# A change to a kernel

A Trainium2 kernel in raw Bass. Each change is traced through the code before it is run; then its result is given, and at the end why.

## The inputs

From the reference program:

~~~python
D_MODEL = 1024
BATCH = 1
SEQ = 512
DEPTH = 1
N_BRANCH = 3
MIX_W = D_MODEL // 2
RWKV_HEAD = 64
RWKV_HEADS = MIX_W // RWKV_HEAD
RWKV_DECAY_RANK = 64
RWKV_A_RANK = 64
RWKV_G_RANK = 128
RWKV_GN_EPS = RWKV_HEAD * 1e-5
S5_GROUP = 16
S5_GROUPS = MIX_W // S5_GROUP
S5_STATE = 64
GLA_HEADS = 4
GLA_DV = MIX_W // GLA_HEADS
GLA_DK = GLA_DV // 2
GLA_GATE_RANK = 16
GLA_GATE_NORM = 16.0
GLA_CHUNK = 64
N_MEM = 256
XA_HEADS = 4
XA_HEAD = D_MODEL // XA_HEADS
D_FF = 2816
CONV_W = 3
NORM_EPS = 1e-6
RWKV_SIZES = (MIX_W, MIX_W, MIX_W, RWKV_DECAY_RANK, RWKV_A_RANK, RWKV_G_RANK)
RWKV_COLS = 3 * MIX_W + RWKV_DECAY_RANK + RWKV_A_RANK + RWKV_G_RANK
S5_COLS = MIX_W
GLA_SIZES = (GLA_HEADS * GLA_DK, GLA_HEADS * GLA_DK, MIX_W, GLA_GATE_RANK, MIX_W)
GLA_COLS = 2 * GLA_HEADS * GLA_DK + 2 * MIX_W + GLA_GATE_RANK
GATE_COLS = N_BRANCH * D_MODEL
IN_SIZES = (RWKV_COLS, S5_COLS, GLA_COLS, GATE_COLS)
N_IN = RWKV_COLS + S5_COLS + GLA_COLS + GATE_COLS
DEPTH_2 = 2
def setup_inputs(seed=0):
    out = dict(first_inputs(seed))
    for name, value in second_inputs(seed + 1).items():
        if name != "x":
            out[name + "_2"] = value
    return out
def setup_inputs(seed=0):
    import zlib
    import numpy as np
    out = dict(_drawn_inputs(seed))
    spreads = {}
    factors = {'rw_w_up': 3.807,
     'rw_a0': 4.933,
     'rw_k_k': 8.0,
     'rw_k_a': 8.0,
     'rw_ln_w': 8.0,
     'rw_ln_b': 8.0,
     's5_a_re': 64.0,
     's5_a_im': 40.856,
     's5_b_re': 58.808,
     's5_b_im': 57.624,
     's5_c_re': 58.96,
     's5_c_im': 57.256,
     's5_log_step': 42.312,
     's5_b_glu': 8.0,
     'gla_norm': 8.0,
     'norm_mem': 8.0,
     'norm_xattn': 8.0,
     'norm_ffn': 3.951,
     'ffn_conv_b': 3.916,
     'ctx_2': 4.053,
     'norm_mix_w_2': 3.673,
     'attn_q_norm_2': 8.0,
     'attn_k_norm_2': 8.0,
     'hgrn_out_norm_2': 6.91,
     'norm_ffn_w_2': 3.218}
    for name, (base, spread) in spreads.items():
        noise = np.random.default_rng([zlib.crc32(name.encode()), seed]).standard_normal(out[name].shape)
        drawn = base * np.exp(spread * noise) if base else spread * noise
        out[name] = __import__('jax').numpy.asarray(drawn.astype(out[name].dtype))
    for name, factor in factors.items():
        out[name] = (out[name] * factor).astype(out[name].dtype)
    return out
~~~

## The kernel

This version passes the check below. Parts that the changes do not touch are left out, as marked.

~~~python
import math
from contextlib import ExitStack, contextmanager
import numpy as np
import concourse.bass as bass
from concourse import mybir
from concourse.alu_op_type import AluOpType as ALU
F32 = mybir.dt.float32
F32R = mybir.dt.float32r
ACT = mybir.ActivationFunctionType
AX = mybir.AxisListType
P = 128
D = 1024
DT = D // P
L = 512
CTX = 256
T = CTX + L
HALF = T // 2
MEM = 256
LAT, CTX_ = slice(CTX, T), slice(0, CTX)
# ... lines 20 to 26 left out
C = 64
SUB = 16
# ... lines 29 to 60 left out
        self.sem, self.base = sem, 0
    def at(self, k, i=None, per=0):
        return self.base + k if i is None else i * per + (self.base + k)
# ... lines 64 to 67 left out
        self.eng, self.sem, self.n, self.i, self.per = eng, count.sem, count.base, None, 0
    def tick(self):
        self.n += 1
        return 1
    def now(self):
        return self.n if self.i is None else self.i * self.per + self.n
# ... lines 74 to 83 left out
        self.nc, self.dram, self.out, self.upto = nc, dram, out, upto
# ... lines 85 to 94 left out
        self.tiles = 0
    def sb(self, name, shape, ctx=None, dtype=F32):
        self.made[name] = self.made.get(name, 0) + 1
        if self.made[name] > 1:
            name += f"_{self.made[name]}"
        return (ctx or self.ctx).enter_context(self.nc.sbuf_tensor(name, shape, dtype))
    def count(self, name):
        if name not in self.counts:
            self.counts[name] = Count(self.ctx.enter_context(self.nc.semaphore(name)))
        return self.counts[name]
    def vec(self, name, t=0, w=1):
        return self.V[:, VCOL[name] + t:VCOL[name] + t + w]
# ... lines 107 to 110 left out
    def stage(self):
        ends = {}
        with self.nc.Block() as block:
            yield block, ends
        for name, k in ends.items():
            self.count(name).base += k
    def engine(self, eng, name, ends):
        return Steps(eng, self.count(name))
# ... lines 119 to 121 left out
def program(nc, dram, out, park, upto=99):
    k = Kernel(nc, dram, out, upto)
    k.park = park
# ... lines 125 to 130 left out
    k.X = k.sb("residual", [P, DT, T])
# ... lines 132 to 140 left out
        c.base = 8
    k.dve_steps = k.count("vector_steps")
# ... lines 143 to 158 left out
        def _(sp):
            sp.dma_start(k.out, k.X[:, :, LAT]).then_inc(stored.sem, 16)
            sp.wait_ge(stored.sem, 16)
# ... lines 162 to 166 left out
    def at(self, t, cols, rows=slice(0, P)):
        c = slice(cols.start - self.first, cols.stop - self.first)
        return self.hi[rows, t, c], self.lo[rows, t, c]
# ... lines 170 to 185 left out
        before = sum(1 for x in lay.owner[:n % lay.per_slot + 1] if x == name) + (n // lay.per_slot) * len(mine)
        return lay.k.emptied[name].sem, self.value(lay.k.emptied[name].base, len(mine), before)
class Layer:
    def __init__(self, k, section, nslots, tiles, nparts, on, split=False):
        self.k, self.tiles, self.nparts, self.split = k, tiles, nparts, split
# ... lines 191 to 221 left out
    def load_ahead(self, sp, keep_free=0):
# ... lines 223 to 236 left out
def linear(k, section, parts, evac, nslots=None, kt=DT, tiles=4, on="vector", per=1, beside=None, more=None,
           weights_move=False, keep_free=0):
    on = [on] * tiles if isinstance(on, str) else on
# ... lines 240 to 268 left out
        def made(count, place, n=1):
# ... lines 270 to 280 left out
            def _(sp):
                lay.load_ahead(sp, keep_free)
# ... lines 283 to 338 left out
def norm(k, src, n, cols, gain, dst, scale=None, shift=None, ones="ones", scalefree=False):
# ... lines 340 to 345 left out
        sq = k.sb("squares", [P, 2, 512], s)
# ... lines 347 to 371 left out
            def _(pe):
                for t in range(n):
                    pe.wait_ge(squared.sem, squared.at(t + 1))
                    pe.matmul(k.PS[4][:, 0:w], k.const("ones"), sq[:, t % 2, 0:w],
                              start=(t == 0), stop=(t == n - 1)).then_inc(summed.sem, 1)
# ... lines 377 to 408 left out
    e.eng.activation(out, mean, ACT.Ln, scale=scale, bias=eps[0:out.shape[0], :]).then_inc(e.sem, e.tick())
    e.eng.wait_ge(e.sem, e.now())
    e.eng.activation(out, out, ACT.Exp, scale=-0.5).then_inc(e.sem, e.tick())
# ... lines 412 to 414 left out
    X = k.X
# ... lines 416 to 428 left out
        def _(v):
            v.sem_inc(k.emptied["vector"].sem, 8)
            v.sem_inc(k.emptied["scalar"].sem, 8)
            for x, eps in k.eps.items():
                v.memset(eps[:], x)
# ... lines 434 to 464 left out
        def _(v):
            e = k.engine(v, "vector_steps", ends)
            for t in range(n):
                v.tensor_copy(k.X[:, t, CTX:T], src[:, t, :]).then_inc(e.sem, e.tick())
                v.wait_ge(e.sem, e.now())
            ends["vector_steps"] = n
def residual_linear(k, section, rhs, kt=DT, tiles=4):
# ... lines 472 to 475 left out
    linear(k, section, [rhs], add, kt=kt, tiles=tiles)
def at(buf, t, a=None, b=None):
    a = 0 if a is None else a
    b = buf.shape[2] if b is None else b
    if isinstance(t, int):
        return buf[:, t, a:b]
    return buf[:, bass.ds(t, 1), a:b].rearrange("p a n -> p (a n)")
# ... lines 483 to 489 left out
        T1 = k.sb("gated", [P, L], s)
# ... lines 491 to 517 left out
                def _(v):
                    e = k.engine(v, "vector_steps", ends)
                    v.tensor_scalar(OM[:], k.vec("mu", 0, 16), -1.0, 1.0, ALU.mult, ALU.add).then_inc(e.sem, e.tick())
                    v.wait_ge(e.sem, e.now())
                    ends["vector_steps"] = 1
# ... lines 523 to 538 left out
def rwkv_gates(k, PR, A, G, KK, LD, GKD, CW):
    squashed, made, taken = k.count("squashed"), k.count("products_ready"), k.count("operands_ready")
    fetched, cleared = k.count("small_weights_loaded"), k.count("window_cleared")
    with ExitStack() as s:
        WS = k.sb("rw_up", [P, 2, MIX], s)
        LOW = k.sb("rw_low", [P, 2, L], s)
        N = k.sb("rw_norms", [P, MT, L], s)
        with k.stage() as (block, ends):
            @block.sync
            def _(sp):
                sp.dma_start(WS[:], k.dram["rw_up"]).then_inc(fetched.sem, 16)
                for n in range(2):
                    ada_load(k, sp, n)
            @block.gpsimd
            def _(g):
                e = k.engine(g, "gpsimd_steps", ends)
                g.memset(CW[:], 0.0).then_inc(e.sem, e.tick())
                g.wait_ge(e.sem, e.now())
                g.sem_inc(cleared.sem, 1)
                ends["gpsimd_steps"] = 1
# ... lines 559 to 633 left out
def rwkv_chunks(k, PR, B, KK, LX, Y, CW):
    products, operands, exps, read = (k.count(x) for x in ("products_ready", "operands_ready", "exps_ready", "exps_used"))
    NH = 4
    with ExitStack() as s:
        def buf(name):
            return k.sb("rwc_" + name, [P, NH, C], s)
        EL, EX, EN, BI, V = (buf(x) for x in ("el", "ex", "en", "bi", "v"))
        BT, KT, VT = (buf(x) for x in ("b_tok", "k_tok", "v_tok"))
        N, NT, F32T, F64T, M2T, A1T, A2T = (buf(x) for x in ("n", "nt", "f32t", "f64t", "m2t", "a1t", "a2t"))
        INV, Z = buf("inv"), buf("z")
        N2, N2T, INVT, FW, R, U = EN, BI, V, N, NT, EN
        EE = k.sb("rwc_end", [P, NH, 1], s)
# ... lines 646 to 664 left out
            def _(sp):
                for n in range(2, ADA_GROUPS):
                    sp.wait_ge(ada_used.sem, ada_used.at(n))
                    ada_load(k, sp, n)
                sp.wait_ge(ada_used.sem, ada_used.at(ADA_GROUPS + 1))
                k.load_slot(sp, k.place["gates0"] + 1)
# ... lines 671 to 896 left out
            def _(a):
                e = k.engine(a, "scalar_steps", ends)
                for t in range(MT):
                    a.wait_ge(products.sem, products.at(SUMS.index((2, t)) + 1))
                    inverse_root(e, B[:, t % 2, 1, :], k.PS[4 * (t % 2) + 2][:], 1.0 / 64, k.eps[GN_EPS])
                    a.sem_inc(rooted.sem, 1)
                ends["scalar_steps"] = 2 * MT
# ... lines 904 to 907 left out
        def keep(e, t, part, ps, at_):
            e.eng.activation(at(U, t), ps[:], ACT.Copy).then_inc(e.sem, e.tick())
            e.eng.wait_ge(e.sem, e.now())
# ... lines 911 to 913 left out
        S = k.sb("s5_gate", [P, MT, L], s)
# ... lines 915 to 920 left out
            def _(v):
                e = k.engine(v, "vector_steps", ends)
                v.tensor_tensor(Y[:], Y[:], S[:], ALU.mult).then_inc(e.sem, e.tick())
                v.wait_ge(e.sem, e.now())
                ends["vector_steps"] = 1
# ... lines 926 to 942 left out
    fetched, done, ready = k.count("small_weights_loaded"), k.count("squashed"), k.count("operands_ready")
    with k.stage() as (block, ends):
        @block.sync
        def _(sp):
            sp.dma_start(SB[:], k.dram["s5b"]).then_inc(fetched.sem, 16)
            sp.dma_start(SC[:], k.dram["s5c"]).then_inc(fetched.sem, 16)
            sp.dma_start(IOTA[:], k.dram["iota"]).then_inc(fetched.sem, 16)
# ... lines 950 to 1012 left out
        ends.update(small_weights_loaded=48, squashed=2, operands_ready=1)
# ... lines 1014 to 1116 left out
        ends.update(turns_ready=ST, angles_ready=ST, tables_ready=ST, drive_used=ST, products_ready=ST, operands_ready=ST,
                    exps_ready=ST, exps_used=MT)
# ... lines 1119 to 1123 left out
        def keep(e, t, part, ps, at_):
            e.eng.activation(at(PG, t), ps[:], ACT.Copy).then_inc(e.sem, e.tick())
            e.eng.wait_ge(e.sem, e.now())
# ... lines 1127 to 1131 left out
    fetched, made, out, back = (k.count(x) for x in ("small_weights_loaded", "products_ready", "squashed", "operands_ready"))
# ... lines 1133 to 1137 left out
            def _(sp):
                sp.dma_start(WG[:], k.dram["gk_up"]).then_inc(fetched.sem, 16)
            @block.tensor
            def _(pe):
                pe.wait_ge(fetched.sem, fetched.at(16))
                for t in range(2):
                    mm = pe.matmul(k.PS[t][:], WG[0:16, t * P:t * P + P], GKD[0:16, :])
                mm.then_inc(made.sem, 1)
# ... lines 1146 to 1175 left out
def gla_chunks(k, PG, GB, OT):
# ... lines 1177 to 1179 left out
    with ExitStack() as s:
        EB, EI, EL = (k.sb("glc_" + n, [P, 2, 2, C], s) for n in ("eb", "ei", "el"))
        DF, KT, AT = (k.sb("glc_" + n, [P, 2, C], s) for n in ("left", "k_tok", "at"))
        V, EE = k.sb("glc_v", [P, 2, 4, C], s), k.sb("glc_end", [P, 2, 2, 1], s)
        VT, S = k.sb("glc_v_tok", [P, 2, P], s), k.sb("glc_state", [P, 2, P], s)
# ... lines 1185 to 1294 left out
        SQ = k.sb("glo_squares", [P, 4, L], s)
# ... lines 1296 to 1310 left out
            def _(pe):
                pe.wait_ge(squared.sem, squared.at(1))
                for h in range(4):
                    pe.matmul(k.PS[h][:], k.const("ones"), SQ[:, h, :]).then_inc(summed.sem, 1)
# ... lines 1315 to 1325 left out
    X = k.X
# ... lines 1327 to 1336 left out
                def _(sp):
                    sp.dma_start(MN[:], k.dram["mem"]).then_inc(loaded.sem, 16)
                    sp.wait_ge(loaded.sem, loaded.at(16))
# ... lines 1340 to 1364 left out
    def __init__(self, parts, partition_start=0):
# ... lines 1366 to 1369 left out
def attention(k, jobs, scale):
# ... lines 1371 to 1384 left out
    with ExitStack() as s:
# ... lines 1386 to 1390 left out
        with k.stage() as (block, ends):
# ... lines 1392 to 1511 left out
            def _(a):
                e = k.engine(a, "scalar_steps", ends)
                def exponentials(u):
# ... lines 1515 to 1524 left out
                def keep(u):
# ... lines 1526 to 1543 left out
def conv_ffn(k):
    X = k.X
    squashed = k.count("squashed")
# ... lines 1547 to 1586 left out
def second_block(k):
    s = k.arena2
    X = k.X
# ... lines 1590 to 1593 left out
    def normed(dst, layer, which, with_ctx=True):
        for c, cols in ((1, LAT), (0, CTX_)):
            if c or with_ctx:
# ... lines 1597 to 1608 stand in the diff
    def swiglu_latent(up, down, layer):
        with ExitStack() as s1:
# ... lines 1611 to 1657 left out
    with ExitStack() as s1:
        OH = k.sb("hgrn_out", [P, DT, L], s1)
        with ExitStack() as s2:
            H = Split(k, "normed", T, s2)
            normed(H.at, 1, 0)
# ... lines 1663 to 1669 stand in the diff
    with k.stage() as (block, ends):
        @block.sync
        def _(sp):
            sp.wait_ge(k.count("context_loaded").sem, 16)
# ... lines 1674 to 1685 left out
def gqa(k, H, project):
    with ExitStack() as s:
        Q = k.sb("gq_queries", [P, DT, T], s)
        V = k.sb("gq_values", [P, T // P, 256], s)
        KH, KL = (k.sb("gq_keys_" + x, [P, 4, T], s, F32R) for x in ("high", "low"))
# ... lines 1691 to 1693 left out
        def keep(buf):
            def run(e, t, part, ps, at_):
                a, b = (CTX, T) if part == 0 else (0, CTX)
                e.eng.activation(at(buf, t, a, b), ps[:, 0:b - a], ACT.Copy).then_inc(e.sem, e.tick())
                e.eng.wait_ge(e.sem, e.now())
            return run
# ... lines 1700 to 1706 left out
        tiles = [(K[:, t, :], "k_norm") for t in range(2)] + [(Q[:, t, :], "q_norm") for t in range(DT)]
# ... lines 1708 to 1711 left out
def pair_attention(k, Q, KH, KL, V, H, scale):
# ... lines 1713 to 1721 left out
        k.count(x) for x in ("scores_ready", "maximum_ready", "exps_ready", "sums_inverted", "probs_ready", "probs_turned",
                             "turned_kept_scalar", "turned_kept_vector", "group_multiplied",
                             "output_high_taken", "products_taken"))
    rounded, parted = k.count("queries_rounded"), k.count("queries_parted")
    with ExitStack() as s:
        QS = k.sb("pa_queries", [P, 2, 2, L], s, F32R)
# ... lines 1728 to 1851 left out
            def _(g):
                for u in range(n_units):
                    x = slice(u % 4, u % 4 + 1)
                    probs = PB[:, u % 3, 0:of(u)[6]]
                    g.wait_ge(inverted.sem, inverted.at(u + 1))
                    g.tensor_scalar(probs, probs, RS[:, x], 1.0, ALU.mult, ALU.mult).then_inc(normed.sem, 1)
# ... lines 1858 to 1887 left out
                def high(j):
                    t, cols, keys = pairs[j]
                    a.wait_ge(multiplied.sem, multiplied.at(last_group[j] + 1))
                    a.activation(H.at(t, cols)[0], k.PS[6 + j % 2][:, 0:cols.stop - cols.start],
                                 ACT.Copy).then_inc(high_taken.sem, 1)
# ... lines 1893 to 1913 left out
def heads_norm_rope(k, tiles, KH, KL):
# ... lines 1915 to 1918 left out
    with ExitStack() as s:
        SQ = k.sb("hn_squares", [P, 2, 2, T // 2], s)
# ... lines 1921 to 1923 left out
        fetched = k.count("small_weights_loaded")
        with k.stage() as (block, ends):
            @block.sync
            def _(sp):
                sp.dma_start(ROPE[:], k.dram["rope"]).then_inc(fetched.sem, 16)
            ends["small_weights_loaded"] = 16
            def halves(x):
                return x.rearrange("p (a n) -> p a n", a=2)
# ... lines 1932 to 2018 left out
def hgrn(k, H, OH):
    C2 = 2 * C
    NCH, NHALF = T // C2, T // C
    LCH, LHALF = L // C2, L // C
    NS = C // SUB
    heads = DT
    g0 = k.place["hgrn"]
    assert g0 == k.used
    names = ("weights_rounded", "weights_split", "projected", "projections_kept", "f_ready", "log_ready", "left_ready",
# ... lines 2028 to 2035 stand in the diff
    USES = [("v_tok", 0, 0, "scalar"), ("v_tok", 0, 1, "scalar"), ("scores", 0, 0, "vector"),
            ("k_tok", 0, 0, "vector"), ("k_tok", 0, 1, "vector"), ("scores", 1, 0, "vector"),
            ("k_tok", 1, 0, "vector"), ("k_tok", 1, 1, "vector"), ("update", 0, 0, "vector"), ("update", 0, 1, "vector"),
            ("update", 1, 0, "vector"), ("update", 1, 1, "vector"), ("out", 0, 0, "vector"), ("norm", 0, 0, "scalar")]
# ... lines 2040 to 2047 left out
    def full(h, key):
        return n["bank_filled"].sem, n["bank_filled"].at(use(h, key) + 1)
    def bank(h, key):
        return k.PS[4 + use(h, key) % 4]
    def halves(x):
        return x.rearrange("p (c n) -> p c n", n=C)
    with ExitStack() as s:
        def sb(name, shape, dtype=F32):
            return k.sb("hg_" + name, shape, s, dtype)
# ... lines 2057 to 2065 stand in the diff
        VS = sb("v", [P, T])
        QD, QF = sb("q_sub", [P, 2, L]), sb("q_full", [P, 2, L])
        KH = sb("k_half", [P, 2, LCH, C])
        EE, EC = sb("half_ends", [P, 2, NHALF]), sb("chunk_ends", [P, 2, NCH])
# ... lines 2070 to 2121 stand in the diff
            return x[:, j % 3]
# ... lines 2123 to 2135 stand in the diff
                def low(wt):
                    if wt >= NT * heads:
# ... lines 2138 to 2141 left out
                    g.tensor_tensor(out, tile_weights(wt), hi.bitcast(F32), ALU.subtract).then_inc(n["weights_split"].sem, 1)
                def add(h):
                    g.wait_ge(n["weights_split"].sem, n["weights_split"].at(min(NT * (h + 1) + 3, NT * heads)))
# ... lines 2145 to 2161 left out
            def _(pe):
                def project(h, first, last):
# ... lines 2164 to 2171 left out
                            pe.wait_ge(n["projections_kept"].sem, n["projections_kept"].at(a - 3))
# ... lines 2173 to 2180 left out
                        mm.then_inc(n["projected"].sem, 1)
# ... lines 2182 to 2189 left out
                    pe.wait_ge(n["projections_kept"].sem, n["projections_kept"].at(NA * h + 7))
# ... lines 2191 to 2196 left out
                    pe.wait_ge(n["keys_scaled"].sem, n["keys_scaled"].at(2 * h + d + 1))
                    pe.wait_ge(n["queries_scaled"].sem, n["queries_scaled"].at(2 * h + d + 1))
# ... lines 2199 to 2214 left out
                def update(h, d):
# ... lines 2216 to 2222 left out
                def out(h):
                    pe.wait_ge(n["scores_added"].sem, n["scores_added"].at(h + 1))
                    pe.wait_ge(*cleared(use(h, ("update", 1, 1))))
                    ps = fill(h, ("out", 0, 0))
                    for c in range(LCH):
                        t = slice(c * C2, c * C2 + C2)
                        pe.matmul(ps[:, t], VT[:, NCH - LCH + c, :], AT[:, c, :], start=True, stop=False)
                        pe.matmul(ps[:, t], SS[:, 0, c, :], QF[:, 0, t], start=False, stop=False)
                        mm = pe.matmul(ps[:, t], SS[:, 1, LCH - 1 - c, :], QF[:, 1, t], start=False, stop=True)
                    filled(mm)
                def norm_sum(h):
                    pe.wait_ge(n["head_squared"].sem, n["head_squared"].at(h + 1))
# ... lines 2235 to 2245 stand in the diff
                    project(h + 1, 3, 4)
                    update(h, 1)
                    project(h + 1, 4, 5)
# ... lines 2249 to 2253 left out
            def _(a):
                e = k.engine(a, "scalar_steps", ends)
                def high(wt):
# ... lines 2257 to 2265 left out
                        a.wait_ge(n["projected"].sem, n["projected"].at(NA * hp + last + 1))
                    a.activation(WH[:, wt % 2, :].rearrange("p (a n) -> p a n", n=P), tile_weights(wt),
                                 ACT.Copy).then_inc(n["weights_rounded"].sem, 1)
                def keep(h, first, last):
                    if h >= heads:
                        return
                    for x in range(first, last):
                        j, part = ACCS[x]
                        c = cols_of[part]
# ... lines 2275 to 2283 stand in the diff
                            a.activation(VS[:, c], ps, ACT.Copy).then_inc(n["projections_kept"].sem, 1)
                        else:
                            if h:
                                a.wait_ge(n["queries_scaled"].sem, n["queries_scaled"].at(2 * h))
                            a.activation(QS, ps, ACT.Copy).then_inc(n["projections_kept"].sem, 1)
                def logs(h):
                    if h >= heads:
# ... lines 2291 to 2314 stand in the diff
                        ps = bank(h, ("v_tok", 0, b))[:, 0:(c1 - c0) * P].rearrange("p (c n) -> p c n", n=P)
                        a.activation(VT[:, c0:c1, :], ps, ACT.Copy).then_inc(n["cleared_by_scalar"].sem, 1)
                def root_log(h):
                    a.wait_ge(*full(h, ("norm", 0, 0)))
                    a.activation(SQ[:], bank(h, ("norm", 0, 0)), ACT.Ln, scale=1.0 / P,
                                 bias=k.eps[NORM_EPS][:]).then_inc(n["cleared_by_scalar"].sem, 1)
                def root(h):
# ... lines 2322 to 2362 stand in the diff
                    v.wait_ge(n["projections_kept"].sem, n["projections_kept"].at(NA * h + 5))
                    v.tensor_scalar(FS[:], FS[:], ONE_LB[:, h:h + 1], LB[:, h:h + 1], ALU.mult, ALU.add).then_inc(e.sem, e.tick())
                    v.wait_ge(e.sem, e.now())
                    v.tensor_scalar(KS[:], FS[:], -1.0, 1.0, ALU.mult, ALU.add).then_inc(e.sem, e.tick())
                    v.wait_ge(e.sem, e.now())
                    v.sem_inc(n["f_ready"].sem, 1)
                def lefts(h):
# ... lines 2370 to 2376 left out
                    for d in range(2):
                        every = halves(FS[:, d, :])
                        lat = every[:, NHALF - LHALF:, :]
                        q4 = QD[:, d, :].rearrange("p (c b n) -> p c b n", b=NS, n=SUB)
                        l4 = lat.rearrange("p c (b n) -> p c b n", n=SUB)
                        if d == 0:
                            v.tensor_copy(q4[:, :, 0, :], l4[:, :, 0, :]).then_inc(e.sem, e.tick())
                            t(q4[:, :, 1:, :], l4[:, :, 1:, :], l4[:, :, 0:NS - 1, SUB - 1:SUB].to_broadcast(
                                [P, LHALF, NS - 1, SUB]), ALU.subtract).then_inc(e.sem, e.tick())
                        else:
                            v.tensor_copy(q4[:, :, NS - 1, :], l4[:, :, NS - 1, :]).then_inc(e.sem, e.tick())
                            t(q4[:, :, 0:NS - 1, :], l4[:, :, 0:NS - 1, :], l4[:, :, 1:, 0:1].to_broadcast(
                                [P, LHALF, NS - 1, SUB]), ALU.subtract).then_inc(e.sem, e.tick())
                        for b in (range(1, NS) if d == 0 else range(NS - 1)):
                            w = slice(0, SUB * (b + 1)) if d == 0 else slice(SUB * b, C)
                            x = SUB * b - 1 if d == 0 else SUB * (b + 1)
                            t(KI[:, d, :, b, w], lat[:, :, x:x + 1].to_broadcast([P, LHALF, w.stop - w.start]),
                              lat[:, :, w], ALU.subtract).then_inc(e.sem, e.tick())
                        x = C - 1 if d == 0 else 0
                        t(halves(KE[:, d, :]), every[:, :, x:x + 1].to_broadcast([P, NHALF, C]), every,
# ... lines 2397 to 2435 stand in the diff
                    ps = bank(h, ("scores", d, 0)).rearrange("p (c n) -> p c n", n=C2)
                    own, other = slice(d * C, d * C + C), slice((1 - d) * C, (1 - d) * C + C)
                    tri = TRI[own, 0:C2].rearrange("p (a n) -> p a n", a=1).to_broadcast([C, LCH, C2])
                    rest = TRI[other, C2:C2 + C].rearrange("p (a n) -> p a n", a=1).to_broadcast([C, LCH, C])
                    t(AT[own], ps[own], tri, ALU.mult).then_inc(e.sem, e.tick())
                    t(A2[other, :, other], ps[other, :, other], rest, ALU.mult).then_inc(e.sem, e.tick())
# ... lines 2442 to 2459 left out
                            v.tensor_scalar(SS[:, d, 0, :], bank(h, ("update", d, 0))[:, 0:P], EC[:, d, c:c + 1], None,
                                            ALU.mult).then_inc(e.sem, e.tick())
# ... lines 2462 to 2468 left out
                def take(h):
                    v.wait_ge(*full(h, ("out", 0, 0)))
                    v.tensor_copy(OH[:, h, :], bank(h, ("out", 0, 0))).then_inc(e.sem, e.tick())
                    v.wait_ge(e.sem, e.now())
                    v.sem_inc(n["cleared_by_vector"].sem, 1)
                    t(SQ[:], OH[:, h, :], OH[:, h, :], ALU.mult).then_inc(n["head_squared"].sem, 1)
                def finish(h):
# ... lines 2476 to 2489 stand in the diff
                    states(h, 1)
# ... lines 2491 to 2498 stand in the diff
                        projections_kept=NA * heads, f_ready=heads, log_ready=heads, left_ready=2 * heads,
# ... lines 2500 to 2506 stand in the diff
    p = np.arange(P)[:, None]
    j = np.arange(P)[None, :]
# ... lines 2509 to 2545 left out
def slots(w, tiles, n=None):
    kt = w.shape[0] // P
    n = n or w.shape[1] // (tiles * P)
    return np.ascontiguousarray(w.reshape(kt, P, n, tiles * P).transpose(2, 1, 0, 3).reshape(n, P, -1))
def lay_out(i):
    a = {n: np.asarray(v) for n, v in i.items()}
    d = {}
    vec = {"norm_mix": columns(a["norm_mix"]), "mu": columns(a["rw_mu"], 16)}
# ... lines 2554 to 2559 left out
        vec[n] = columns(a[m])
# ... lines 2561 to 2568 left out
    vec["q_norm"] = columns(np.tile(a["attn_q_norm_2"].reshape(-1), 2))
    vec["k_norm"] = columns(np.tile(a["attn_k_norm_2"].reshape(-1), 2))
# ... lines 2571 to 2579 left out
    q, kk, v, gkd, go, gates = (w[:, :256], w[:, 256:512], w[:, 512:1024], w[:, 1024:1040], w[:, 1040:1552],
# ... lines 2581 to 2595 left out
    heads = np.concatenate([np.arange(64) + 64 * ((2 * (t // 4) + p) * 4 + t % 4) for t in range(8) for p in range(2)])
    qkv = a["attn_w_qkv_2"][0]
    d["q2"], d["k2"], d["v2"] = slots(qkv[:, :D][:, heads], 4), slots(qkv[:, D:D + 256], 2), slots(qkv[:, D + 256:], 2)
    d["wo2"] = slots(a["attn_w_o_2"][0][heads], 4)
# ... lines 2600 to 2606 stand in the diff
    d["rw_up"] = np.stack([np.concatenate([a["rw_w_up"][0], a["rw_a_up"][0]]), a["rw_g_up"][0]], axis=1)
    gk = np.zeros((P, 256), np.float32)
# ... lines 2609 to 2621 left out
def kernel(**inputs):
# ... lines 2623 to 2626 left out
    dram = {n: nc.dram_tensor("in_" + n, v.shape, F32, kind="ExternalInput").ap() for n, v in arrays.items()}
    out = nc.dram_tensor("out", (P, DT, L), F32, kind="ExternalOutput").ap()
    park = nc.dram_tensor("park", (P, DT, L), F32, kind="Internal").ap()
# ... lines 2630 to 2632 left out
~~~

## The check

Each version is built for the chip and then run in the instruction-level simulator with its race detector on. The run must end, and the outputs must be finite and agree with the reference within bounds. A version can fail by a data race, a semaphore race, a deadlock, NaN or inf, wrong values, a read of memory that it has not written, or a refusal by the build. The simulator fills memory that was never written with NaN and refuses most reads of bytes that still belong to an earlier tile.

## Change 1, to the kernel above

~~~diff
--- before.py
+++ after.py
@@ -1597,12 +1597,14 @@
                 norm(k, lambda t: X[:, t, cols], DT, (0, cols.stop - cols.start),
                      lambda t: GN[:, 2 * layer + which, t, c:c + 1], lambda t: dst(t, cols),
                      shift=lambda t: MOD[:, 48 * layer + 24 * which + t, c:c + 1])
-    def gated(section, rhs, layer, which, parts, kt=DT, tiles=4):
+    def gated(section, rhs, layer, which, parts, kt=DT, tiles=4, back=None):
         def add(e, t, part, ps, at_):
             x = at(X, t, CTX, T) if part == 0 else at(X, t, 0, CTX)
             row = t + (48 * layer + 24 * which + 16)
             g = (MOD[:, row, 1 - part:2 - part] if isinstance(t, int)
                  else MOD[:, bass.ds(row, 1), 1 - part:2 - part].rearrange("p a n -> p (a n)"))
+            if back is not None:
+                e.eng.wait_ge(*back)
             e.eng.scalar_tensor_tensor(x, ps[:, 0:x.shape[-1]], g, x, ALU.mult, ALU.add).then_inc(e.sem, e.tick())
             e.eng.wait_ge(e.sem, e.now())
         linear(k, section, [rhs(LAT), rhs(CTX_)][:parts], add, kt=kt, tiles=tiles)
@@ -1663,7 +1665,8 @@
             hgrn(k, H, OH)
         if k.upto == 22:
             return debug_copy(k, OH, DT)
-        gated("wo3", lambda c: lambda kk: OH[:, kk, :], 1, 0, 1)
+        parked = k.count("residual_parked")
+        gated("wo3", lambda c: lambda kk: OH[:, kk, :], 1, 0, 1, back=(parked.sem, parked.at(16)))
     swiglu_latent("ffn_up3", "ffn_down3", 1)
     norm(k, lambda t: X[:, t, LAT], DT, (0, L), lambda t: k.vec("final2", t), lambda t: X[:, t, LAT])
 def modulation(k, MOD, GN):
@@ -2028,8 +2031,8 @@
              "left_exp", "keys_scaled", "queries_scaled", "scores_masked", "scores_added", "states_ready",
              "bank_filled", "cleared_by_vector", "cleared_by_scalar", "head_squared", "head_rooted", "head_finished", "residual_parked")
     n = {x: k.count(x) for x in names}
-    GATE, FORWARD, BACKWARD, VALUE, QUERY = range(5)
-    ACCS = [(GATE, 0), (FORWARD, 0), (FORWARD, 1), (BACKWARD, 0), (BACKWARD, 1), (VALUE, 0), (VALUE, 1), (QUERY, 0)]
+    FORWARD, BACKWARD, GATE, VALUE, QUERY = range(5)
+    ACCS = [(FORWARD, 0), (FORWARD, 1), (BACKWARD, 0), (BACKWARD, 1), (GATE, 0), (VALUE, 0), (VALUE, 1), (QUERY, 0)]
     NA, NT = len(ACCS), 5
     cols_of = (LAT, CTX_)
     ORDER = ((0, 1, 2, 3, 4), (1, 0, 5, 4, 3))
@@ -2057,9 +2060,8 @@
         XF = k.X[:].rearrange("p t n -> p (t n)")
         KI = XF[:, 0:2 * LHALF * NS * C].rearrange("p (d c b n) -> p d c b n", d=2, c=LHALF, b=NS)
         x0 = 2 * LHALF * NS * C
-        GS = XF[:, x0:x0 + 2 * L].rearrange("p (a n) -> p a n", a=2)
-        QS = XF[:, x0 + 2 * L:x0 + 3 * L]
-        QH = XF[:, x0 + 3 * L:x0 + 4 * L].rearrange("p (d c n) -> p d c n", d=2, c=LCH)
+        GS = XF[:, x0:x0 + 3 * L].rearrange("p (a n) -> p a n", a=3)
+        QS = XF[:, x0 + 3 * L:x0 + 4 * L]
         LB, ONE_LB, LT = sb("lb", [P, DT]), sb("one_less_lb", [P, DT]), sb("lb_t", [P, 3, DT])
         WH, WL = (sb("weights_" + x, [P, 2, DT * P], F32R) for x in ("high", "low"))
         FS, KS, KE = (sb(x, [P, 2, T]) for x in ("decay", "k", "k_end"))
@@ -2070,52 +2072,11 @@
         KT, VT = sb("k_tok", [P, 2, 5, P]), sb("v_tok", [P, NCH, P])
         AT = sb("scores", [P, LCH, C2])
         SS = sb("states", [P, 2, LCH, P])
-        SQ = sb("sq", [P, L])
+        SQ, A2 = sb("sq", [P, L]), sb("scores_rest", [P, LCH, C2])
+        QH = sb("q_half", [P, 2, LCH, C])
         TRI = sb("triangles", [P, C2 + C])
         fetched = k.count("small_weights_loaded")
-        A2 = SQ[:].rearrange("p (c n) -> p c n", c=LCH)
         done, back = k.count("squashed"), k.count("operands_ready")
-        with k.stage() as (block, ends):
-            @block.sync
-            def _(sp):
-                sp.dma_start(TRI[:], k.dram["tri"]).then_inc(fetched.sem, 16)
-                sp.dma_start(k.park, k.X[:, :, LAT]).then_inc(n["residual_parked"].sem, 16)
-                sp.wait_ge(n["residual_parked"].sem, n["residual_parked"].at(16))
-                sp.wait_ge(fetched.sem, fetched.at(16))
-                ends["small_weights_loaded"] = 16
-            @block.vector
-            def _(v):
-                e = k.engine(v, "vector_steps", ends)
-                l0, l1 = k.vec("lb0", 0, DT), k.vec("lb1", 0, DT)
-                v.tensor_tensor(LT[:, 0, :], l0, l1, ALU.max).then_inc(e.sem, e.tick())
-                v.wait_ge(e.sem, e.now())
-                v.tensor_tensor(LT[:, 1, :], l0, LT[:, 0, :], ALU.subtract).then_inc(e.sem, e.tick())
-                v.wait_ge(e.sem, e.now())
-                v.tensor_tensor(LT[:, 2, :], l1, LT[:, 0, :], ALU.subtract).then_inc(e.sem, e.tick())
-                v.wait_ge(e.sem, e.now())
-                v.sem_inc(back.sem, 1)
-                v.wait_ge(done.sem, done.at(1))
-                v.tensor_tensor(LT[:, 1, :], LT[:, 1, :], LT[:, 2, :], ALU.add).then_inc(e.sem, e.tick())
-                v.wait_ge(e.sem, e.now())
-                v.reciprocal(LT[:, 1, :], LT[:, 1, :]).then_inc(e.sem, e.tick())
-                v.wait_ge(e.sem, e.now())
-                v.tensor_tensor(LB[:], LT[:, 2, :], LT[:, 1, :], ALU.mult).then_inc(e.sem, e.tick())
-                v.wait_ge(e.sem, e.now())
-                v.tensor_scalar(ONE_LB[:], LB[:], -1.0, 1.0, ALU.mult, ALU.add).then_inc(e.sem, e.tick())
-                v.wait_ge(e.sem, e.now())
-                v.wait_ge(n["residual_parked"].sem, n["residual_parked"].at(16))
-                v.memset(KI[:], 0.0).then_inc(e.sem, e.tick())
-                v.wait_ge(e.sem, e.now())
-                ends["vector_steps"] = e.n - k.dve_steps.base
-            @block.scalar
-            def _(a):
-                e = k.engine(a, "scalar_steps", ends)
-                a.wait_ge(back.sem, back.at(1))
-                a.activation(LT[:, 1:3, :], LT[:, 1:3, :], ACT.Exp).then_inc(e.sem, e.tick())
-                a.wait_ge(e.sem, e.now())
-                a.sem_inc(done.sem, 1)
-                ends["scalar_steps"] = 1
-            ends.update(squashed=1, operands_ready=1)
         def tile_weights(wt):
             h, j = divmod(wt, NT)
             x = k.ring[:, (g0 + 2 * h + j // 3) % 2, 0:3 * DT * P].rearrange("p (a j n) -> p j a n", j=3, n=P)
@@ -2123,13 +2084,14 @@
         with k.stage() as (block, ends):
             @block.sync
             def _(sp):
+                sp.dma_start(k.park, k.X[:, :, LAT]).then_inc(n["residual_parked"].sem, 16)
+                sp.dma_start(TRI[:], k.dram["tri"]).then_inc(fetched.sem, 16)
                 for h in range(heads):
                     for x, last in enumerate((3, NT)):
                         sp.wait_ge(n["weights_split"].sem, n["weights_split"].at(NT * h + last))
                         k.load_slot(sp, g0 + 2 * h + x + 2)
                 sp.wait_ge(n["head_finished"].sem, n["head_finished"].at(heads))
                 sp.dma_start(k.X[:, :, LAT], k.park).then_inc(n["residual_parked"].sem, 16)
-                sp.wait_ge(n["residual_parked"].sem, n["residual_parked"].at(32))
             @block.gpsimd
             def _(g):
                 e = k.engine(g, "gpsimd_steps", ends)
@@ -2235,11 +2197,11 @@
                     filled(pe.matmul(fill(h, ("norm", 0, 0)), k.const("ones"), SQ[:]))
                 project(0, 0, NA)
                 for h in range(heads):
-                    project(h + 1, 0, 1)
+                    project(h + 1, 0, 2)
                     turn_values(h)
                     scores(h, 0)
                     turn_keys(h, 0)
-                    project(h + 1, 1, 3)
+                    project(h + 1, 2, 3)
                     scores(h, 1)
                     turn_keys(h, 1)
                     update(h, 0)
@@ -2275,9 +2237,11 @@
                         a.wait_ge(n["projected"].sem, n["projected"].at(NA * h + x + 1))
                         ps = k.PS[(NA * h + x) % 4][:, 0:c.stop - c.start]
                         if j == GATE:
-                            if h >= 2:
-                                a.wait_ge(n["head_finished"].sem, n["head_finished"].at(h - 1))
-                            a.activation(GS[:, h % 2, :], ps, ACT.Sigmoid).then_inc(n["projections_kept"].sem, 1)
+                            if h == 0:
+                                a.wait_ge(n["residual_parked"].sem, n["residual_parked"].at(16))
+                            if h >= 3:
+                                a.wait_ge(n["head_finished"].sem, n["head_finished"].at(h - 2))
+                            a.activation(GS[:, h % 3, :], ps, ACT.Sigmoid).then_inc(n["projections_kept"].sem, 1)
                         elif j in (FORWARD, BACKWARD):
                             a.activation(FS[:, j - FORWARD, c], ps, ACT.Sigmoid).then_inc(n["projections_kept"].sem, 1)
                         elif j == VALUE:
@@ -2291,24 +2255,25 @@
                         return
                     a.wait_ge(n["f_ready"].sem, n["f_ready"].at(h + 1))
                     a.activation(FS[:], FS[:], ACT.Ln).then_inc(n["log_ready"].sem, 1)
-                def exponentials(h):
+                def exponentials(h, d):
                     if h >= heads:
                         return
-                    for d in range(2):
-                        a.wait_ge(n["left_ready"].sem, n["left_ready"].at(2 * h + d + 1))
-                        lat = halves(FS[:, d, :])[:, NHALF - LHALF:, :]
-                        for b in range(NS):
-                            w = slice(0, SUB * (b + 1)) if d == 0 else slice(SUB * b, C)
-                            if b == (0 if d == 0 else NS - 1):
-                                a.activation(KI[:, d, :, b, w], lat[:, :, w], ACT.Exp, scale=-1.0).then_inc(e.sem, e.tick())
-                            else:
-                                a.activation(KI[:, d, :, b, w], KI[:, d, :, b, w], ACT.Exp).then_inc(e.sem, e.tick())
-                        a.activation(KE[:, d, :], KE[:, d, :], ACT.Exp).then_inc(e.sem, e.tick())
-                        a.activation(EE[:, d, :], halves(FS[:, d, :])[:, :, C - 1 if d == 0 else 0], ACT.Exp).then_inc(e.sem, e.tick())
-                        a.activation(QD[:, d, :], QD[:, d, :], ACT.Exp).then_inc(e.sem, e.tick())
-                        a.activation(QF[:, d, :], FS[:, d, LAT], ACT.Exp).then_inc(e.sem, e.tick())
-                        a.wait_ge(e.sem, e.now())
-                        a.sem_inc(n["left_exp"].sem, 1)
+                    if h and d == 0:
+                        a.wait_ge(*full(h - 1, ("out", 0, 0)))
+                    a.wait_ge(n["left_ready"].sem, n["left_ready"].at(2 * h + d + 1))
+                    lat = halves(FS[:, d, :])[:, NHALF - LHALF:, :]
+                    for b in range(NS):
+                        w = slice(0, SUB * (b + 1)) if d == 0 else slice(SUB * b, C)
+                        if b == (0 if d == 0 else NS - 1):
+                            a.activation(KI[:, d, :, b, w], lat[:, :, w], ACT.Exp, scale=-1.0).then_inc(e.sem, e.tick())
+                        else:
+                            a.activation(KI[:, d, :, b, w], KI[:, d, :, b, w], ACT.Exp).then_inc(e.sem, e.tick())
+                    a.activation(KE[:, d, :], KE[:, d, :], ACT.Exp).then_inc(e.sem, e.tick())
+                    a.activation(EE[:, d, :], halves(FS[:, d, :])[:, :, C - 1 if d == 0 else 0], ACT.Exp).then_inc(e.sem, e.tick())
+                    a.activation(QD[:, d, :], QD[:, d, :], ACT.Exp).then_inc(e.sem, e.tick())
+                    a.activation(QF[:, d, :], FS[:, d, LAT], ACT.Exp).then_inc(e.sem, e.tick())
+                    a.wait_ge(e.sem, e.now())
+                    a.sem_inc(n["left_exp"].sem, 1)
                 def keep_values(h):
                     for b, (c0, c1) in enumerate(((0, 4), (4, NCH))):
                         a.wait_ge(*full(h, ("v_tok", 0, b)))
@@ -2322,41 +2287,56 @@
                     a.wait_ge(*cleared(use(h, ("norm", 0, 0))))
                     a.activation(SQ[:], SQ[:], ACT.Exp, scale=-0.5).then_inc(n["head_rooted"].sem, 1)
                 high(0)
+                a.wait_ge(back.sem, back.at(1))
+                a.activation(LT[:, 1:3, :], LT[:, 1:3, :], ACT.Exp).then_inc(done.sem, 1)
                 high(1)
-                keep(0, 0, 1)
-                high(2)
-                keep(0, 1, 3)
-                high(3)
-                keep(0, 3, 5)
-                high(4)
-                logs(0)
-                keep(0, 5, 7)
-                high(NT)
-                exponentials(0)
-                keep(0, 7, 8)
-                high(NT + 1)
-                for h in range(heads):
-                    w = NT * (h + 1)
-                    keep(h + 1, 0, 1)
+                for h in range(heads + 1):
+                    w = NT * h
+                    keep(h, 0, 2)
                     high(w + 2)
-                    keep_values(h)
-                    keep(h + 1, 1, 3)
+                    if h:
+                        keep_values(h - 1)
+                    keep(h, 2, 4)
                     high(w + 3)
-                    keep(h + 1, 3, 5)
+                    keep(h, 4, 5)
                     high(w + 4)
-                    logs(h + 1)
-                    keep(h + 1, 5, 7)
+                    logs(h)
+                    keep(h, 5, 7)
                     high(w + NT)
-                    root_log(h)
-                    exponentials(h + 1)
-                    root(h)
-                    keep(h + 1, 7, 8)
+                    exponentials(h, 0)
+                    keep(h, 7, 8)
                     high(w + NT + 1)
+                    exponentials(h, 1)
+                    if h:
+                        root_log(h - 1)
+                        root(h - 1)
                 ends["scalar_steps"] = e.n - k.act_steps.base
             @block.vector
             def _(v):
                 e = k.engine(v, "vector_steps", ends)
                 t = v.tensor_tensor
+                def lower_bounds():
+                    l0, l1 = k.vec("lb0", 0, DT), k.vec("lb1", 0, DT)
+                    t(LT[:, 0, :], l0, l1, ALU.max).then_inc(e.sem, e.tick())
+                    v.wait_ge(e.sem, e.now())
+                    t(LT[:, 1, :], l0, LT[:, 0, :], ALU.subtract).then_inc(e.sem, e.tick())
+                    v.wait_ge(e.sem, e.now())
+                    t(LT[:, 2, :], l1, LT[:, 0, :], ALU.subtract).then_inc(e.sem, e.tick())
+                    v.wait_ge(e.sem, e.now())
+                    v.sem_inc(back.sem, 1)
+                    v.wait_ge(done.sem, done.at(1))
+                    t(LT[:, 1, :], LT[:, 1, :], LT[:, 2, :], ALU.add).then_inc(e.sem, e.tick())
+                    v.wait_ge(e.sem, e.now())
+                    v.reciprocal(LT[:, 1, :], LT[:, 1, :]).then_inc(e.sem, e.tick())
+                    v.wait_ge(e.sem, e.now())
+                    t(LB[:], LT[:, 2, :], LT[:, 1, :], ALU.mult).then_inc(e.sem, e.tick())
+                    v.wait_ge(e.sem, e.now())
+                    v.tensor_scalar(ONE_LB[:], LB[:], -1.0, 1.0, ALU.mult, ALU.add).then_inc(e.sem, e.tick())
+                    v.wait_ge(e.sem, e.now())
+                def clear_keys():
+                    v.wait_ge(n["residual_parked"].sem, n["residual_parked"].at(16))
+                    v.memset(KI[:], 0.0).then_inc(e.sem, e.tick())
+                    v.wait_ge(e.sem, e.now())
                 def decays(h):
                     if h >= heads:
                         return
@@ -2397,39 +2377,39 @@
                           ALU.subtract).then_inc(e.sem, e.tick())
                         v.wait_ge(e.sem, e.now())
                         v.sem_inc(n["left_ready"].sem, 1)
-                def scale_keys(h):
+                def scale_keys(h, d):
                     if h >= heads:
                         return
-                    for d in range(2):
-                        v.wait_ge(n["left_exp"].sem, n["left_exp"].at(2 * h + d + 1))
-                        kc = halves(KS[:, d, :])
-                        for b in range(NS):
-                            w = slice(0, SUB * (b + 1)) if d == 0 else slice(SUB * b, C)
-                            t(KI[:, d, :, b, w], kc[:, NHALF - LHALF:, w], KI[:, d, :, b, w], ALU.mult).then_inc(e.sem, e.tick())
-                        t(KE[:, d, :], KS[:, d, :], KE[:, d, :], ALU.mult).then_inc(e.sem, e.tick())
-                        t(EC[:, d, :], EE[:, d, 0::2], EE[:, d, 1::2], ALU.mult).then_inc(e.sem, e.tick())
-                        v.wait_ge(e.sem, e.now())
-                        ke = KE[:, d, :].rearrange("p (c x n) -> p c x n", x=2, n=C)
-                        ee = EE[:, d, :].rearrange("p (c x) -> p c x", x=2)
-                        v.tensor_copy(KH[:, d], ke[:, NCH - LCH:, d, :]).then_inc(e.sem, e.tick())
-                        v.wait_ge(e.sem, e.now())
-                        t(ke[:, :, d, :], ke[:, :, d, :], ee[:, :, 1 - d:2 - d].to_broadcast([P, NCH, C]),
-                          ALU.mult).then_inc(e.sem, e.tick())
-                        v.wait_ge(e.sem, e.now())
-                        v.sem_inc(n["keys_scaled"].sem, 1)
-                def scale_queries(h):
+                    v.wait_ge(n["left_exp"].sem, n["left_exp"].at(2 * h + d + 1))
+                    kc = halves(KS[:, d, :])
+                    for b in range(NS):
+                        w = slice(0, SUB * (b + 1)) if d == 0 else slice(SUB * b, C)
+                        t(KI[:, d, :, b, w], kc[:, NHALF - LHALF:, w], KI[:, d, :, b, w], ALU.mult).then_inc(e.sem, e.tick())
+                    t(KE[:, d, :], KS[:, d, :], KE[:, d, :], ALU.mult).then_inc(e.sem, e.tick())
+                    t(EC[:, d, :], EE[:, d, 0::2], EE[:, d, 1::2], ALU.mult).then_inc(e.sem, e.tick())
+                    v.wait_ge(e.sem, e.now())
+                    ke = KE[:, d, :].rearrange("p (c x n) -> p c x n", x=2, n=C)
+                    ee = EE[:, d, :].rearrange("p (c x) -> p c x", x=2)
+                    v.tensor_copy(KH[:, d], ke[:, NCH - LCH:, d, :]).then_inc(e.sem, e.tick())
+                    v.wait_ge(e.sem, e.now())
+                    t(ke[:, :, d, :], ke[:, :, d, :], ee[:, :, 1 - d:2 - d].to_broadcast([P, NCH, C]),
+                      ALU.mult).then_inc(e.sem, e.tick())
+                    v.wait_ge(e.sem, e.now())
+                    v.sem_inc(n["keys_scaled"].sem, 1)
+                def scale_queries(h, d):
+                    if h >= heads:
+                        return
                     v.wait_ge(n["projections_kept"].sem, n["projections_kept"].at(NA * h + NA))
-                    for d in range(2):
-                        t(QD[:, d, :], QS, QD[:, d, :], ALU.mult).then_inc(e.sem, e.tick())
-                        t(QF[:, d, :], QS, QF[:, d, :], ALU.mult).then_inc(e.sem, e.tick())
-                        v.wait_ge(e.sem, e.now())
-                        qf = QF[:, d, :].rearrange("p (c x n) -> p c x n", x=2, n=C)
-                        ee = EE[:, d, NHALF - LHALF:].rearrange("p (c x) -> p c x", x=2)
-                        v.tensor_copy(QH[:, d], qf[:, :, 1 - d, :]).then_inc(e.sem, e.tick())
-                        v.wait_ge(e.sem, e.now())
-                        v.sem_inc(n["queries_scaled"].sem, 1)
-                        t(qf[:, :, 1 - d, :], qf[:, :, 1 - d, :], ee[:, :, d:d + 1].to_broadcast([P, LCH, C]),
-                          ALU.mult).then_inc(e.sem, e.tick())
+                    t(QD[:, d, :], QS, QD[:, d, :], ALU.mult).then_inc(e.sem, e.tick())
+                    t(QF[:, d, :], QS, QF[:, d, :], ALU.mult).then_inc(e.sem, e.tick())
+                    v.wait_ge(e.sem, e.now())
+                    qf = QF[:, d, :].rearrange("p (c x n) -> p c x n", x=2, n=C)
+                    ee = EE[:, d, NHALF - LHALF:].rearrange("p (c x) -> p c x", x=2)
+                    v.tensor_copy(QH[:, d], qf[:, :, 1 - d, :]).then_inc(e.sem, e.tick())
+                    v.wait_ge(e.sem, e.now())
+                    v.sem_inc(n["queries_scaled"].sem, 1)
+                    t(qf[:, :, 1 - d, :], qf[:, :, 1 - d, :], ee[:, :, d:d + 1].to_broadcast([P, LCH, C]),
+                      ALU.mult).then_inc(e.sem, e.tick())
                     v.wait_ge(e.sem, e.now())
                 def mask(h, d):
                     v.wait_ge(*full(h, ("scores", d, 0)))
@@ -2476,14 +2456,21 @@
                     v.wait_ge(n["head_rooted"].sem, n["head_rooted"].at(h + 1))
                     v.scalar_tensor_tensor(OH[:, h, :], OH[:, h, :], k.vec("out_norm", h), SQ[:], ALU.mult, ALU.mult).then_inc(e.sem, e.tick())
                     v.wait_ge(e.sem, e.now())
-                    t(OH[:, h, :], OH[:, h, :], GS[:, h % 2, :], ALU.mult).then_inc(n["head_finished"].sem, 1)
+                    t(OH[:, h, :], OH[:, h, :], GS[:, h % 3, :], ALU.mult).then_inc(n["head_finished"].sem, 1)
+                lower_bounds()
+                clear_keys()
                 decays(0)
                 lefts(0)
-                scale_keys(0)
+                scale_keys(0, 0)
+                scale_queries(0, 0)
+                v.wait_ge(fetched.sem, fetched.at(16))
                 for h in range(heads):
-                    scale_queries(h)
+                    scale_keys(h, 1)
+                    scale_queries(h, 1)
                     mask(h, 0)
                     keep_keys(h, 0)
+                    if h:
+                        finish(h - 1)
                     mask(h, 1)
                     keep_keys(h, 1)
                     states(h, 0)
@@ -2491,8 +2478,9 @@
                     decays(h + 1)
                     take(h)
                     lefts(h + 1)
-                    finish(h)
-                    scale_keys(h + 1)
+                    scale_keys(h + 1, 0)
+                    scale_queries(h + 1, 0)
+                finish(heads - 1)
                 ends["vector_steps"] = e.n - k.dve_steps.base
             NUH = NU * heads
             ends.update(weights_rounded=NT * heads, weights_split=NT * heads, projected=NA * heads,
@@ -2500,7 +2488,7 @@
                         left_exp=2 * heads, keys_scaled=2 * heads, queries_scaled=2 * heads, scores_masked=heads,
                         scores_added=heads, bank_filled=NUH, cleared_by_vector=owners.count("vector"),
                         cleared_by_scalar=owners.count("scalar"), head_squared=heads, head_rooted=heads, head_finished=heads,
-                        residual_parked=32)
+                        residual_parked=16, squashed=1, operands_ready=1, small_weights_loaded=16)
     k.used += 2 * heads
 def constants():
     c = {}
@@ -2600,7 +2588,7 @@
     for n, l in (("2", 0), ("3", 1)):
         d["ffn_up" + n] = slots(a["ffn_w_in_2"][l][:, order], 4)
         d["ffn_down" + n] = slots(a["ffn_w_out_2"][l], 1)
-    h = a["hgrn_w_in_2"][0].reshape(D, 5, 8, P)[:, [1, 2, 3, 4, 0]].transpose(0, 2, 1, 3).reshape(D, 5 * D)
+    h = a["hgrn_w_in_2"][0].reshape(D, 5, 8, P)[:, [2, 3, 1, 4, 0]].transpose(0, 2, 1, 3).reshape(D, 5 * D)
     h = np.concatenate([h.reshape(D, DT, 5 * P), np.zeros((D, DT, P), np.float32)], axis=2).reshape(D, 6 * D)
     d["hgrn"] = slots(h, 3)
     d["wo3"] = slots(a["hgrn_w_o_2"][0], 4)
~~~

### Trace

1. Hunks in order.
 - `gated`: new argument `back`; the evacuation waits on it before writing X.
 - wo3 call: `back=(parked.sem, parked.at(16))`.
 - Accumulator order: F, F, B, B, GATE, V, V, Q; tile ids renumbered.
 - X aliases: `GS` three slots, `QS` moved, `QH` moved out. `A2` and `QH` become own SBUF buffers.
 - Setup stage removed; its work goes into the main stage. sp's two waits go, and so does the wait at 32.
 - PE: `project` pieces 0-2 and 2-3.
 - ACT: gate wait, per-direction `exponentials`, one loop to `heads + 1`.
 - DVE: `lower_bounds`, `clear_keys`, split scaling, later `finish`.
 - `ends`: residual_parked 16, plus squashed, operands_ready, small_weights_loaded.
 - Host: column order `[2, 3, 1, 4, 0]`.

2. Does `parked.at(16)` name the restore? Park adds 16 and restore adds 16, so the semaphore ends at 32. `ends` advances the base by 16 only, and `at` gives 16 + 16 = 32 when called after `hgrn`. The disagreement between 32 increments and a base of 16 is therefore intended. `linear` defaults to `on="vector"`, so the evacuating engine itself waits before it touches X. The Trainium skill's DMA page says only the full increment means that data landed; 32 is both DMAs in full.

3. Can the waits at 16 be met by parts of both DMAs? That page warns about two DMAs in flight on one semaphore. Restore is issued after `sp.wait_ge(n["head_finished"].sem, n["head_finished"].at(heads))`. DVE reaches that count only after `clear_keys` saw 16, and after `head_rooted` from ACT, which saw 16 at its h == 0 gate. So the park has landed before restore is issued, which also orders the read of `k.park` after its write.

4. Who writes X before the park has read it? KI memset waits for 16 on DVE. `lefts(0)` follows it, and ACT's KI writes wait for `left_ready`. GS(0) waits for 16 on ACT, and QS(0) is later on ACT. FS, written first, is not in X. Sizes: KI 2·8·4·64 = 4096, GS 1536, QS 512, total 6144 = 8·768, exactly X.
 At the end, the last readers are PE scores, DVE scaling and `finish(7)`, all behind `head_finished` 8.

5. Column and tile order. Old `[1,2,3,4,0]` with G,F,B,V,Q gives G=1, F=2, B=3, V=4, Q=0. New F,B,G,V,Q is `[2,3,1,4,0]`, a match. `FS[:, j - FORWARD, c]` gives 0 and 1. `decays` waits for 8h+5: acc 0 to 4, all four FS parts included. `turn_values` waits for 8h+7: both VALUE parts still at 5 and 6.

6. Weight buffers are two deep, by `wt % 2`. Last accumulators are now F 1, B 3, G 4, V 6, Q 7. ACT calls `high(5h+2)` after `keep(h,0,2)`, `high(5h+3)` after acc 3, `high(5h+4)` after acc 4, `high(5h+5)` after acc 6, `high(5h+6)` after acc 7. Each follows a keep that waited on the projection of tile wt−2. So ACT's overwrite is covered by program order even without knowing how `last` is formed. Pool's `low` has its waits in lines left out.

7. GS with three slots: head h overwrites head h−3. The wait is `head_finished.at(h - 2)`, so heads 0 to h−3 are finished. h=3 waits for 1, h=7 for 5. `finish(h-3)` runs in DVE loop h−2, and the gate is next needed by `decays(h)` in loop h−1, later. No cycle.

8. FS: `keep(h,0,2)` overwrites FS after `exponentials(h-1,1)` on ACT, which waited for `left_ready` 2h and for its own steps. DVE reads of FS in `lefts(h-1)` precede that count. Closed.

9. KI, QD, QF, QH, KH, KE against PE of the preceding head. DVE's `take(h)` waits for `full(h, ("out", 0, 0))`, and stands before `lefts(h+1)`, `scale_keys(h+1,0)` and `scale_queries(h+1,0)`. The TensorE page says matmuls complete in program order, so scores(h), turn_keys(h) and out(h) have read. ACT's QF overwrite has its own new wait on out(h−1). QS waits for `queries_scaled` 2h, both directions of every earlier head.

10. Does the split of directions read something early? `scale_keys(h,0)` and `scale_queries(h,0)` use only EE[:, 0], published by `left_exp` 2h+1. EC[:, 0] is overwritten after `states(h)` on DVE. The last QF multiply follows the `queries_scaled` increment, but `v.wait_ge(e.sem, e.now())` closes each call and `out` waits for `scores_added`, behind the masks. Counts still rise as 2h+1, 2h+2.

11. SQ and A2. `A2` is written in blocks [64:128, 64:128] and [0:64, 0:64]; the adder's lines are left out. In head 0 the old alias SQ had no other earlier writer, so an adder reading outside those blocks would already have met unwritten memory. A2's next write, in `mask(h+1,0)`, follows `take(h)`, whose out(h) waited for `scores_added`. SQ: `finish(h-1)` reads it before `take(h)` rewrites it; `root` precedes through `head_rooted`. QH is written before the count that scores wait for.

12. Start of the stage. DVE makes LT and increments `back`; ACT, after `high(0)`, waits for 1, runs Exp and increments `done`; DVE continues. Neither depends on the projections. `decays(0)` follows on DVE, so LB is ready. TRI's printed use is `mask` on DVE, after `fetched.at(16)`. The ends of squashed, operands_ready and small_weights_loaded equal the increments.

13. Deadlock, middle head h. PE `project(h+1,0,2)` needs wt 5h+5, made after `keep(h,5,7)`, and acc (h,5) kept; both exist. scores(h,0) needs scaled keys and queries: ACT `exponentials(h,0)`, `keep(h,7,8)`, both before `root_log(h-1)`. k_tok use 3 takes the bank of norm(h−1), cleared by `root_log(h-1)`, which waits on norm_sum(h−1), reached after take(h−1). k_tok use 4 takes v_tok's bank, cleared by `keep_values(h)` after `keep(h+1,0,2)`, and those projections precede `turn_values(h)`. DVE's `finish(h-1)` waits for `root(h-1)`, which needs nothing from mask(h,1). `exponentials(h,0)` waits for out(h−1); that needs Pool's add, whose weights up to 5h+2 come from the earlier `high(5h+2)`. No cycle among printed lines; PE lines 2249 to 2253 are left out.
 Last trip: ACT h = 8 runs only keep_values(7), root_log(7), root(7); DVE ends with `finish(7)`. The scaling calls return at `h >= heads`.

14. Space grows by 2 KiB for A2 and 2 KiB for QH per partition. The total cannot be formed from the printed lines. Operands are ordinary SBUF views on the same engines.

15. No fault was found. The riskiest access is the restore into X left in flight past the stage while wo3 accumulates into X; `e.eng.wait_ge(*back)` at 32 closes it. What remains open is the unprinted space total and the unprinted waits of Pool and PE. Forecast: the version passes.

Verdict before the run: it passes the check (chance of passing: 84 in 100).

### Result

The version passed the check. It also gave the right result on a Trainium2 chip.

## Why change 1 passed

A near version failed with a data race:

~~~text
RaceCondition: Single-core race (core 0)
WRITE(residual) without proper synchronization with prior op READ(residual) that updates residual_parked to 16, but this WRITE only waited on residual_parked >= 0. The prior op is SDMA packets on HWDGE queue of SP (qSPDynamicHW) engines 0,1,2,3,4,5,6,7,8,9,10,11,12,13,14,15 (#133 on engine 0).
Prior Instruction I-17531 :  SP DMACopy out=[dt.float32@park_set:[[512, 1024], [1, 1], [1, 512]]] in=[dt.float32@residual_set+256:[[6144, 128], [768, 8], [1, 512]]] queue=qSPDynamicHW mode=Copy oob_is_err=True cce_op=AluOpType.bypass single_packet=False ant_dge_precooked=False  update:S[residual_parked]+=16
[cut]
~~~

From that version to this one:

~~~diff
--- before.py
+++ after.py
@@ -2238,4 +2238,6 @@
                         ps = k.PS[(NA * h + x) % 4][:, 0:c.stop - c.start]
                         if j == GATE:
+                            if h == 0:
+                                a.wait_ge(n["residual_parked"].sem, n["residual_parked"].at(16))
                             if h >= 3:
                                 a.wait_ge(n["head_finished"].sem, n["head_finished"].at(h - 2))
~~~

The rule comes from the code: in `hgrn`, KI, GS and QS are views of the residual X, so nothing may write them until the park DMA has read `k.X[:, :, LAT]`.

The old setup stage waited for `residual_parked` 16 before the main stage. The change removes it and issues the park in the main stage, beside the projections.

GS starts at 2·8·4·64 = 4096. Tile 5 starts at 5·768 = 3840 and its latent columns at 4096, so slot 0 of GS is exactly the latent part of tile 5, which the park reads.

ACT reaches `keep(0, 4, 5)` having waited on `back.at(1)`, which DVE raises before `clear_keys` waits for the park. DVE's wait therefore gives ACT nothing. Only the `if h == 0:` wait for `residual_parked` 16 orders the sigmoid.

The near version lacks exactly those two lines. Its message names the park as the prior READ(residual) and says the WRITE waited only on `residual_parked >= 0`. The writing instruction is cut; it is likely head 0's GS sigmoid, since the KI memset has its own wait, and ACT's KI and QS writes come after `left_ready`, behind that memset.

The trace in hindsight. The forecast was right. Step 4 decided it: "GS(0) waits for 16 on ACT" is the line whose absence made the near version race. Step 15 ranked the restore as riskiest, and no run shows that access failing; the gate is the place a run shows breaking.

Step 11 on the adder, step 6 on Pool's waits and step 13 on PE's remaining lines rested on left-out lines, as did step 5 in giving the 8h+7 wait to `turn_values`. Recounting confirms 6144 columns, 5h+3 split tiles before the preceding head's add, and 2 KiB each for A2 and QH. The pass settles the open space total and, for the simulator, the unprinted waits; the separate chip run gave the right result.

To carry over. When a saving DMA is moved from an earlier stage into the stage that reuses its source, check each engine's first write to every alias of that source for its own ordering after the DMA's full semaphore count; another engine's wait helps only if a later signal from it reaches the writer first.
